# A change to a kernel

A Trainium2 kernel in raw Bass. Each change is traced through the code before it is run; then its result is given, and at the end why.

## The inputs

From the reference program:

~~~python
D_MODEL = 1024
BATCH = 1
SEQ = 256
DEPTH = 2
CHUNK = 64
N_META = 16
Q_BLOCK = 128
PAD = Q_BLOCK - N_META
N_A_LAYERS = DEPTH // 2
N_B_LAYERS = DEPTH - N_A_LAYERS
RMS_EPS = 1e-6
GN_EPS = 1e-5
ROPE_THETA = 10000.0
MASK_VALUE = -1e30
RET_HEADS = 4
RET_QK_DIM = D_MODEL // RET_HEADS
RET_V_DIM = 2 * D_MODEL // RET_HEADS
RET_IN = 2 * RET_HEADS * RET_QK_DIM + 2 * RET_HEADS * RET_V_DIM
MLA_HEADS = 8
MLA_NOPE = 128
MLA_ROPE = 64
MLA_V = 128
MLA_Q_RANK = 768
MLA_KV_RANK = 512
FFN_HIDDEN = ((8 * D_MODEL + 3 * 256 - 1) // (3 * 256)) * 256
DEPTH_2 = 1
H_A = 8
HD_A = 64
W_A = H_A * HD_A
MOBA_BLOCK = 256
MOBA_TOPK = 3
Q_CHUNK = 64
NUM_BUCKETS = 32
MAX_EXACT = NUM_BUCKETS // 2
MAX_DISTANCE = 128
H_B = 4
HD_B = 128
W_B = H_B * HD_B
CONV_K = 4
DN_CHUNK = 64
N_GROUPS = 4
EXPERTS_PER_GROUP = 8
TOPK_IN_GROUP = 2
D_FF_EXPERT = 256
D_IN = 3 * W_A + 4 * W_B + 2 * H_B + 2 * D_MODEL
N_MOD = 6
EPS = 1e-6
NEG = -1e30
_drawn_inputs = setup_inputs
def setup_inputs(seed=0):
    out = dict(first_inputs(seed))
    for name, value in second_inputs(seed + 1).items():
        if name != "x":
            out[name + "_2"] = value
    return out
def setup_inputs(seed=0):
    import zlib
    import numpy as np
    out = dict(_drawn_inputs(seed))
    spreads = {}
    factors = {'norm_mix_g': 3.749,
     'norm_ffn_g': 4.391,
     'ret_gn_g': 8.0,
     'mla_norm_kv_g': 8.0,
     'mla_kv_a_norm_g': 8.0,
     'mla_q_a_norm_g': 8.0,
     'rel_bias_2': 3.152,
     'final_norm_w_2': 7.78,
     'norm1_w_2': 8.0,
     'norm2_w_2': 4.781,
     'b_mod_2': 3.458,
     'onorm_w_2': 8.0,
     'b_rg_2': 8.0,
     'b_re_2': 23.304}
    for name, (base, spread) in spreads.items():
        noise = np.random.default_rng([zlib.crc32(name.encode()), seed]).standard_normal(out[name].shape)
        drawn = base * np.exp(spread * noise) if base else spread * noise
        out[name] = jnp.asarray(drawn.astype(out[name].dtype))
    for name, factor in factors.items():
        out[name] = (out[name] * factor).astype(out[name].dtype)
    return out
~~~

## The kernel

This version passes the check below. Parts that the changes do not touch are left out, as marked.

~~~python
import numpy as np
import concourse.bass as bass
from concourse import mybir
from concourse.alu_op_type import AluOpType as ALU
from contextlib import ExitStack
F32 = mybir.dt.float32
F32R = mybir.dt.float32r
I32 = mybir.dt.int32
ACT = mybir.ActivationFunctionType
AX = mybir.AxisListType
D = 1024
KD = 8
NMETA = 16
NX = 256
NT = NMETA + NX
HID = 2816
KH = HID // 128
# ... lines 18 to 20 left out
NRAW, NHI, NLO = 4, 3, 3
# ... lines 22 to 96 left out
DEC = (0, 272, 528)
# ... lines 98 to 102 left out
class Queue:
# ... lines 104 to 106 left out
        for tok in after:
# ... lines 108 to 113 left out
    def wait_one(self, sem, n):
        self.clock = max(self.clock, WHEN.get((sem.name, n), 0.0) + 0.08)
        if self.seen.get(sem.name, 0) < n:
# ... lines 117 to 154 left out
class Parts(list):
    def __init__(self, n, *lanes):
        super().__init__([None] * n)
        self.lanes = lanes
class Program:
# ... lines 160 to 164 left out
        self.bank = [ctx.enter_context(nc.psum_tensor(f"bank{i}", [128, 512], F32)) for i in range(8)]
# ... lines 166 to 171 left out
    def place(self, name, free, at, dtype=F32):
# ... lines 173 to 196 left out
    def a(self, out, in_, func, *after, scale=1.0, bias=None, accum=None):
        kw = {"scale": scale}
        if bias is not None:
            kw["bias"] = bias
        if accum is not None:
            kw["accum_out"] = accum
        self.table(func)
        return self.act.do(lambda e: e.activation(out, in_, func, **kw), *after,
                           cost=0.1 + width(out) * 0.00083 + 0.09 * (bias is not None) + 0.09 * (not isinstance(scale, float)))
# ... lines 206 to 210 left out
    def tt(self, q, out, x, y, op, *after):
        cost = 0.15 + width(out) * 0.0021 if q is self.pool else 0.065 + width(out) * 0.00104
        return q.do(lambda e: e.tensor_tensor(out, x, y, op), *after, cost=cost)
    def stt(self, q, out, x, s, y, op0, op1, *after):
        return q.do(lambda e: e.scalar_tensor_tensor(out=out, in0=x, scalar=s, in1=y, op0=op0, op1=op1), *after,
                    cost=0.065 + min(width(out), 64) * 0.001 + width(out) * 0.00104)
    def ts(self, q, out, x, s1, s2, op0, op1, *after):
        cost = 0.1 + width(out) * 0.0033 if q is self.pool else 0.065 + width(out) * 0.0009
        if s2 is None:
            return q.do(lambda e: e.tensor_scalar(out, x, s1, None, op0=op0), *after, cost=cost)
        return q.do(lambda e: e.tensor_scalar(out, x, s1, s2, op0=op0, op1=op1), *after, cost=cost)
# ... lines 222 to 225 left out
    def spawn(self, lane, *gens):
        for g in gens:
            self.lanes.setdefault(lane, []).append([g, None])
    def ready(self, lane):
# ... lines 230 to 232 left out
        need = gens[0][1]
        if callable(need):
            need = need()
# ... lines 236 to 240 left out
        got = next(gens[0][0], "end")
# ... lines 242 to 253 left out
        for _ in range(STEPS[self.phase]):
# ... lines 255 to 260 left out
    def need(self, given, *lanes):
        while not given():
            self.force(*lanes)
    def drain(self, *but):
        while any(v for k, v in self.lanes.items() if k not in but):
            self.force(*(k for k in self.lanes if k not in but))
# ... lines 267 to 296 left out
    def split_hi(self, c, half):
        if c < self.nchunk:
            free = self.pe_done[c - NHI] if c >= NHI else None
            w = slice(CW // 2 * half, CW // 2 * half + CW // 2)
            self.hi_done[c, half] = self.a(self.whi[c % NHI][:, w], self.raw[c % NRAW][:, w], ACT.Copy,
                                           self.raw_in[c, half], free)
    def split_lo(self, c, half):
        if c < self.nchunk:
            free = self.pe_done[c - NLO] if c >= NLO else None
            w = slice(CW // 2 * half, CW // 2 * half + CW // 2)
            self.lo_done[c, half] = self.tt(self.dve, self.wlo[c % NLO][:, w], self.raw[c % NRAW][:, w],
                                            self.whi[c % NHI][:, w].bitcast(F32), ALU.subtract,
                                            self.hi_done[c, half], free)
    def tile(self, bank, n, xhi, xlo, start, stop, *after, last=False):
        c, t = divmod(self.tile_at, CH)
        hi = self.whi[c % NHI][:, 128 * t:128 * t + 128]
        lo = self.wlo[c % NLO][:, 128 * t:128 * t + 128]
        out = self.bank[bank][:, 0:n]
        self.until(*after, self.lo_done[c, t // 8])
        self.mm(out, hi, xhi, start, False, *after, self.lo_done[c, t // 8])
        self.mm(out, hi, xlo, False, False)
        last = last or t == CH - 1
        tok = self.mm(out, lo, xhi, False, stop, last=last)
# ... lines 320 to 332 left out
    def wide(self, banks, x, done):
        for k in range(len(x)):
            hi, lo, tok = self.wanted(x, k)
# ... lines 336 to 339 left out
            for i, b in enumerate(banks):
                s = slice(128 * i, 128 * i + 128)
                self.until(tok, self.lo_done[c, t // 8])
                self.mm(self.bank[b][:, :], hi[:, s], wh, k == 0, False, tok, self.lo_done[c, t // 8],
                        self.bank_free[b] if k == 0 else None)
                self.mm(self.bank[b][:, :], lo[:, s], wh, False, False)
                got = self.mm(self.bank[b][:, :], hi[:, s], wl, False, end, last=True)
# ... lines 347 to 350 left out
    def group(self, bank, n, x, done):
        for k in range(len(x)):
            hi, lo, tok = self.wanted(x, k)
            end = k == len(x) - 1
            got = self.tile(bank, n, hi, lo, k == 0, end, self.bank_free[bank] if k == 0 else None, tok, last=end)
# ... lines 356 to 359 left out
    def wanted(self, x, k):
        while x[k] is None:
            self.force(*x.lanes)
        return x[k]
    def groups(self, banks, n, x, done, at=None):
        toks = []
        for k in range(len(x)):
            hi, lo, tok = self.wanted(x, k)
# ... lines 368 to 370 left out
            for b in banks:
                got = self.tile(b, n, hi, lo, k == 0, end, self.bank_free[b] if k == 0 else None, tok, last=end)
# ... lines 373 to 378 left out
        self.polls()
    def split(self, hi, lo, x, *after, q=None, g=None):
        q = q or self.dve
        if g is None:
            t = self.a(hi, x, ACT.Copy, *after)
# ... lines 384 to 389 stand in the diff
        self.k, self.last = 0, None
    def add(self, x, *after):
        p, n = self.p, self.n
        if self.k == 0:
            self.last = self.read = p.tt(p.pool, self.acc[:, 0:n], x, x, ALU.mult, *after)
        else:
            s = self.read = p.tt(p.pool, self.sq[:, 0:n], x, x, ALU.mult, *after, self.last)
            self.last = p.tt(p.pool, self.acc[:, 0:n], self.acc[:, 0:n], self.sq[:, 0:n], ALU.add, s)
        self.k += 1
    def fast(self, x, sqs, *after):
        p, n = self.p, self.n
        if self.k == 0:
            self.last = p.tt(p.pool, self.acc[:, 0:n], x, x, ALU.mult, *after)
            self.added = [None, None]
        else:
            i = self.k % 2
            s = p.tt(p.pool, sqs[i][:, 0:n], x, x, ALU.mult, *after, self.added[i])
            self.last = self.added[i] = p.tt(p.dve, self.acc[:, 0:n], self.acc[:, 0:n], sqs[i][:, 0:n], ALU.add, s,
                                             self.last)
        self.k += 1
    def finish(self, out, bank, given, tiles):
        p, n = self.p, self.n
        yield lambda: [self.last, p.cst_in] if self.k == tiles else None
        p.pe.wait(p.cst_in)
        cuts = TILES if n == NT else ((0, 128), (128, 256))
        w = len(cuts)
        c = p.columns(3 * w)
        v, t, r = c[:, 0:w], c[:, w:2 * w], c[:, 2 * w:3 * w]
        for i, (a, b) in enumerate(cuts):
            done = p.mm(p.bank[bank][:, i:i + 1], self.acc[:, a:a + 128], p.ones[:, 0:1], True, True, self.last,
                        p.bank_free[bank] if i == 0 else None, last=i == w - 1)
        x = p.ts(p.dve, v, p.bank[bank][:, 0:w], 1.0 / self.count, self.eps, ALU.mult, ALU.add, done)
        p.bank_free[bank] = [x]
        x = rsqrt(p, r, v, t, x)
        yield x
        y = spread(p, out, bank, r, cuts, x)
        given(done, y, r, x)
# ... lines 427 to 434 left out
def rsqrt(p, out, v, tmp, *after):
    d = p.dve
    t = p.ts(d, out.bitcast(I32), v.bitcast(I32), -0.5, float(0x5f3759df), ALU.mult, ALU.add, *after)
    t = p.tt(d, tmp, out, out, ALU.mult, t)
    t = p.tt(d, tmp, tmp, v, ALU.mult, t)
    t = p.stt(d, tmp, tmp, -10.0 / 3.0, tmp, ALU.add, ALU.mult, t)
    t = p.stt(d, out, tmp, 5.0, out, ALU.add, ALU.mult, t)
    t = p.tt(d, tmp, out, out, ALU.mult, t)
    t = p.stt(d, tmp, tmp, -27.0 / 1024.0, v, ALU.mult, ALU.mult, t)
    return p.stt(d, out, tmp, 0.5625, out, ALU.add, ALU.mult, t)
def layer0(p):
    io, dve, pool, bank, free = p.io, p.dve, p.pool, p.bank, p.bank_free
    at = p.scratch
    both = []
    for n, size in (("q1", NT), ("q2", NT), ("k1", NT), ("k2", NT)):
        pair = []
        for i in range(2):
            t, at = p.place(f"{n}_{i}", [size], at)
# ... lines 453 to 458 left out
    gm, at = p.place("gm", [2, NT], at)
# ... lines 460 to 476 left out
    sq, at = p.place("sq0", [NT], (at + 31) // 32 * 32)
# ... lines 478 to 487 left out
    x, R, acc = p.xa, p.R, p.acc
# ... lines 489 to 491 left out
    norm = Norm(p, p.acc, p.sq, NT, D, 1e-6)
    xs = []
    for k in range(KD):
        norm.fast(h[:, k, :], (p.sq, sq), hin[k])
        xs.append((x[0][:, k, :], x[1][:, k, :],
                   p.split(x[0][:, k, :], x[1][:, k, :], h[:, k, :], hin[k], p.vec_in, g=g[:, k:k + 1])))
# ... lines 498 to 506 left out
    def factor(done, rdone, r, tok):
        p.acc_free = done
# ... lines 509 to 519 left out
    def rope(hd, which, banks, ready):
# ... lines 521 to 529 left out
        free[banks[0]], free[banks[1]] = [c], [d]
        t1 = p.tt(pool, y1[:, :], r[0], r[1], ALU.subtract, a, b, free_y)
# ... lines 532 to 534 left out
    def attention(hd, box):
# ... lines 536 to 542 left out
        for j, (a, b) in enumerate(TILES):
            bk, col, i0, i1 = spots[j]
            out = bank[bk][0:b - a, col:col + i1 - i0]
            for d in range(2):
                t = p.mm(out, k[d][:, a:b], q[d][:, i0:i1], d == 0, d == 1, box["qk"],
                         free[bk] if col == 0 else None, last=d == 1)
# ... lines 549 to 551 left out
        for j, (a, b) in enumerate(TILES):
            bk, col, i0, i1 = spots[j]
            w = i1 - i0
            t = p.stt(dve, PT[0:b - a, DEC[j]:DEC[j] + w], bank[bk][0:b - a, col:col + w], box0["r"][0:b - a, j:j + 1],
# ... lines 556 to 558 left out
        free[4], free[5] = [pt[0]], [pt[1], pt[2]]
# ... lines 560 to 570 left out
        for j, (a, b) in enumerate(TILES):
            bk = (6, 7, 4)[j]
            t = p.a(vtok[0:b - a, j, :], bank[bk][0:b - a, :], ACT.Copy, sd[j], o_done)
# ... lines 574 to 580 left out
        for i, (a, b) in enumerate(TILES):
            bk = ob[i]
            for j in range(i + 1):
                ja, jb = TILES[j]
                col = DEC[j] + a - spots[j][2]
                t = p.mm(bank[bk][0:b - a, :], PT[0:jb - ja, col:col + b - a], vtok[0:jb - ja, j, :], j == 0, j == i,
# ... lines 587 to 594 left out
        t = p.ts(dve, v, mv[:, :, 1], 1e-5, None, ALU.add, None, tmv, z_done)
        t = rsqrt(p, rs[:, 1, :], v, rs[:, 2, :], t)
        t = p.stt(dve, rs[:, 3, :], mv[:, :, 0], -1.0, rs[:, 1, :], ALU.mult, ALU.mult, t)
        tn = []
        for i, (a, b) in enumerate(TILES):
            u = p.a(on[0:b - a, i, :], bank[ob[i]][0:b - a, :], ACT.Identity, t, z_done,
                    scale=rs[0:b - a, 1, i:i + 1], bias=rs[0:b - a, 3, i:i + 1])
# ... lines 602 to 604 left out
        for m in range(4):
            yield lambda: None if box["g"][m] is None else [*tn, box["g"][m]]
# ... lines 607 to 612 left out
            t = p.stt(dve, z, bank[bk][:, 0:NT], gn[:, f:f + 1], sg[:, m, :], ALU.mult, ALU.mult, t,
                      box["g"][m], zs[f - 2][2] if f >= 2 else None)
            free[bk] = [t]
            zs[f] = (zh[:, f, :], zl[:, f, :], p.split(zh[:, f, :], zl[:, f, :], z, t))
# ... lines 617 to 619 left out
    for hd in range(4):
        box = {"v": [None] * 4, "g": [None] * 4}
# ... lines 622 to 624 left out
        if hd == 0:
            p.groups([0, 1, 2, 3], NT, xs, [take] * 4)
            p.need(lambda: "C" in box0, "norm")
        for b in range(4):
            if hd:
                p.group(b, NT, xs, take)
# ... lines 631 to 633 left out
        if hd == 0:
            p.need(lambda: "Rtok" in box0, "norm")
        p.spawn("attention", attention(hd, box))
        p.need(lambda: past["v"] >= hd, "attention")
        for m in range(4):
            def evac_v(b, tok):
                t = p.a(vraw[:, b, :], bank[b][:, 0:NT], ACT.Copy, tok, vt_done)
                free[b] = [t]
                box["v"][b] = t
            p.group(m, NT, xs, evac_v)
        p.need(lambda: past["z"] >= hd, "attention")
        for m in range(4):
            def evac_g(b, tok):
                t = p.tt(dve, gm[:, b % 2, :], bank[b][:, 0:NT], R[:, :], ALU.mult, tok,
                         box["g"][b - 2] if b > 1 else box_g[b + 2])
                free[b] = [t]
                box["g"][b] = p.a(sg[:, b, :], gm[:, b % 2, :], ACT.Silu, t, z_done)
# ... lines 651 to 661 stand in the diff
        p.bank_free[b] = [t]
        norm.add(hm, t, p.acc_free)
# ... lines 664 to 670 stand in the diff
    return xs, norm
def ffn(p, xs, norm, n, c0, nexts, at):
    dve, pool, bank, free = p.dve, p.pool, p.bank, p.bank_free
    layer = p.layer
    th, at = p.place(f"th{layer}", [KH, n], at, F32R)
# ... lines 676 to 680 left out
    R = p.R[:, 0:n]
    ts = [None] * KH
    box = {}
    prod = [None] * KH
    def evac(m, which, b, tok):
        i = m % 2
        p.need(lambda: "R" in box, "norm")
        if which == 0:
            t = p.tt(dve, m1[:, i, :], bank[b][:, 0:n], R, ALU.mult, tok, box["R"], prod[m - 2] if m > 1 else None)
            free[b] = [t]
            box[m] = p.a(s1[:, i, :], m1[:, i, :], ACT.Silu, t)
        else:
            t = p.tt(dve, m3[:, i, :], bank[b][:, 0:n], R, ALU.mult, tok, prod[m - 2] if m > 1 else None)
            free[b] = [t]
            t = p.tt(pool, tp[:, i, :], s1[:, i, :], m3[:, i, :], ALU.mult, t, box[m],
                     ts[m - 2][2] if m > 1 else None)
            prod[m] = t
            ts[m] = (th[:, m, :], tl[:, m, :], p.split(th[:, m, :], tl[:, m, :], tp[:, i, :], t, q=pool))
    def factor(done, rdone, r, tok):
        p.acc_free, box["R"] = done, rdone
    p.spawn("norm", norm.finish(R, 6, factor, KD))
    p.groups([0, 1, 2, 3], n, xs, [lambda b, tok, i=i: evac(i // 2, i % 2, b, tok) for i in range(4)])
    b = 4
    mod = p.mod
    p.spawn("mod", mod.slabs())
    for i in range(4, 2 * KH):
        p.group(b, n, xs, lambda b, tok: evac(i // 2, i % 2, b, tok))
        b = (b + 1) % 6
    if nexts is None:
        mod.hurry = True
        p.need(lambda: mod.turned == 6, "mod")
        modulation_columns(p)
# ... lines 713 to 723 stand in the diff
    io, dve, pool, bank, free = p.io, p.dve, p.pool, p.bank, p.bank_free
    at = p.scratch
    ckvh, at = p.place("ckvh", [4, NT], at, F32R)
    ckvl, at = p.place("ckvl", [4, NT], at, F32R)
    cqh, at = p.place("cqh", [6, NX], at, F32R)
    cql, at = p.place("cql", [6, NX], at, F32R)
    ct, at = p.place("ct", [2, NT], at)
# ... lines 731 to 734 left out
    vr = ct
# ... lines 736 to 738 left out
    R2, at = p.place("R2", [NT], at)
# ... lines 740 to 743 left out
    pt0, _ = p.place("pt0", [2, NX], p.acc2_at)
# ... lines 745 to 754 left out
    R = p.R
    box = {}
    cs = []
    def factor(name):
        def given(done, rdone, r, tok):
            p.acc_free, box[name], box[name, "col"] = done, rdone, (r, tok)
# ... lines 761 to 776 stand in the diff
    def rope(out, b, n, c0, r, tok, *after):
        t = p.tt(dve, xr[:, 0:n], bank[b][:, 0:n], r, ALU.mult, tok, rope_state["x"], *after)
        free[b] = [t]
        rope_state["x"] = None
        def later():
            u = p.mm(bank[7][:, 0:n], perm, xr[:, 0:n], True, True, t, free[7], tab_in, last=True)
# ... lines 783 to 785 left out
            s = p.tt(pool, out, yr[:, 0, 0:n], yr[:, 1, 0:n], ALU.add, v, w)
            rope_state["x"], rope_state["y"] = [u, v], s
            return s
        return later
    pend = {}
# ... lines 791 to 810 stand in the diff
    vin = {}
    vfree = [None, None]
    vdone = {}
    vcount = [0]
    def values():
        for half in range(2):
            for hh in range(4):
                h = 4 * half + hh
                yield lambda: vin.get(h)
                for i, (a, b) in enumerate(TILES):
                    t = p.tr(bank[4 + i][0:b - a, 128 * hh:128 * hh + 128], vr[:, h % 2, a:b], p.ident, vin[h],
                             free[4 + i] if hh == 0 else None, last=i == 2 or hh == 3)
                    if hh == 3:
                        box[f"vt{i}"] = t
# ... lines 825 to 830 stand in the diff
                                scale=box["R2", "col"][0][0:b - a, i:i + 1])
                        free[4 + i] = [u]
# ... lines 833 to 839 stand in the diff
        free[b] = [vin[h]]
        if h == 0:
            p.spawn("values", values())
# ... lines 843 to 849 stand in the diff
        i2, r0 = h % 2, 64 * (h % 2)
        yield lambda: [qnd[h], knd[h], qrd[h // 2], box["kr"]] if (h // 4, 2) in vdone else None
        b = 4 + i2
        sc = bank[b]
        for (o, q0, n) in ((0, 0, 144), (144, 128, 272)):
# ... lines 855 to 859 left out
        for i, (o, n) in enumerate(((0, 144), (144, 272))):
            tm.append(p.dve.do(lambda e, o=o, n=n, i=i: e.tensor_tensor_reduce(
                out=sm[:, i2, o:o + n], in0=sc[:, o:o + n], in1=mask[:, o:o + n], scale=1.0, scalar=-3e38,
                op0=ALU.add, op1=ALU.max, accum_out=mx[:, i2, i:i + 1]), t, smf[i2]))
        free[b] = [tm[1]]
        t = p.ts(dve, mx[:, i2, 2:4], mx[:, i2, 0:2], -SC, None, ALU.mult, None, *tm)
        te = []
        for i, (o, n) in enumerate(((0, 144), (144, 272))):
            te.append(p.a(ex[:, i2, o:o + n], sm[:, i2, o:o + n], ACT.Exp, t, ptf[i2], scale=SC,
# ... lines 869 to 872 left out
        for i, (o, n) in enumerate(((0, 144), (144, 272))):
            tn.append(p.ts(dve, ex[:, i2, o:o + n], ex[:, i2, o:o + n], mx[:, i2, 6 + i:7 + i], None, ALU.mult,
# ... lines 875 to 882 left out
        a1 = p.a(pt1[:, i2, :], bank[6][:, 0:384], ACT.Copy, t, box.get(("pv", i2)))
        a0 = p.cp(dve, pt0[0:16, i2, :], bank[7][0:16, 0:NX], t, box.get(("pv", i2)))
        free[6], free[7] = [a1], [a0]
# ... lines 886 to 892 left out
        u = p.a(oh[:, h, :], sc[:, 0:256], ACT.Copy, t)
        w = p.tt(dve, ol[:, h, :], sc[:, 0:256], oh[:, h, :].bitcast(F32), ALU.subtract, u)
        free[b] = [w]
        os_[h] = (oh[:, h, :], ol[:, h, :], w)
    for pr in range(4):
        b0 = 0
# ... lines 899 to 904 stand in the diff
        def evac_qr(b, tok):
            p.need(lambda: "R3" in box, "norm")
            pend["qr"] = rope(qr[:, pr, :], b, NX, NMETA, R3[:, :], tok, box["R3"])
        p.group(2, NX, cq, evac_qr)
        for e in range(2):
            def evac_qn(b, tok):
                h = 2 * pr + e
                if e == 0:
                    qrd[pr] = pend["qr"]()
                qnd[h] = p.tt(dve, qn[:, h, :], bank[b][:, 0:NX], R3[:, :], ALU.mult, tok, box["R3"])
                free[b] = [qnd[h]]
            p.group((3, 0)[e], NX, cq, evac_qn)
# ... lines 917 to 923 stand in the diff
        self.p, self.step, self.limit = p, 0, MOD0
        self.bufs = []
        for i in range(4):
            t, at = p.place(f"wm{i}", [CW // 2], at)
            self.bufs.append(t)
        self.out, at = p.place("msb", [512], at)
        self.ring = Ring(p.sp, [p.sem(f"s_wm{i}") for i in range(4)])
        self.inn, self.free, self.summed = {}, {}, None
        self.turned, self.hurry = 0, False
    def load(self, i):
        if i < self.limit and i not in self.inn:
            r, k = divmod(i, 8)
            c = r % 2 * (CW // 2)
            self.inn[i] = self.ring.load(i % 4, self.bufs[i % 4][:, :], self.p.io["wm"][r // 2 * 8 + k][:, c:c + CW // 2],
                                         self.free.get(i - 4), self.p.scratch_free)
# ... lines 939 to 944 left out
    def slabs(self):
        p = self.p
        bank = p.bank[7]
        while self.step < self.limit:
# ... lines 949 to 953 left out
            for c in (slice(0, 512), slice(512, 1024)):
                if k == 0:
                    t = p.a(w[:, c], w[:, c], ACT.Copy, self.inn[i], self.silu, scale=s)
                else:
                    t = p.stt(p.dve, w[:, c], w[:, c], s, prev[:, c], ALU.mult, ALU.add, self.inn[i], self.silu,
# ... lines 959 to 965 left out
            if k == 7:
# ... lines 967 to 972 left out
                if r % 2:
                    t = p.a(self.out[:, :], bank[:, :], ACT.Copy, t)
# ... lines 975 to 986 left out
def bias_table(p, at):
# ... lines 988 to 994 left out
    t = p.stt(p.dve, row[0:8, :], p.bank[7][0:8, 0:384], 8.0, rb[0:8, 392:776], ALU.mult, ALU.add, t)
    p.bank_free[7] = [t]
    skew = p.io["skew"]
    src = row[0:8, :].unsqueeze(1).to_broadcast([8, 128, 384])
    p.skewed = s.load(2, bass.AP(tensor=skew.tensor, offset=0, ap=[[128 * 385, 8], [385, 128], [1, 384]]), src, t)
    p.outs.append(p.skewed)
# ... lines 1001 to 1019 stand in the diff
    return xs, xd, na, nb
def modulation_columns(p):
    m = p.modc
    hi, lo = p.xd
    t = p.ts(p.dve, p.fa[:, :], m[:, 8:16], 1.0, None, ALU.add, None, *p.mod_done)
    t = p.tt(p.dve, p.a1[:, :], p.fa[:, :], p.g("norm1"), ALU.mult, t)
    u = p.tt(p.dve, p.fa[:, :], p.a1[:, :], p.g("final_g"), ALU.mult, t)
    t = p.ts(p.dve, p.a2[:, :], m[:, 32:40], 1.0, None, ALU.add, None)
    t = p.tt(p.dve, p.a2[:, :], p.a2[:, :], p.g("norm2"), ALU.mult, t)
    v = p.ts(p.dve, p.g1h[:, :], m[:, 16:24], 0.5, None, ALU.mult, None)
    p.fab_done = [t, u, v]
    def shift(*after):
        two = m[:, 0:8].unsqueeze(2).to_broadcast([128, 8, 2])
        w = p.a(hi[:, :, NX:NX + 2], two, ACT.Copy, *p.mod_done, *after)
        return p.tt(p.dve, lo[:, :, NX:NX + 2], two, hi[:, :, NX:NX + 2].bitcast(F32), ALU.subtract, w)
    p.shift = shift
def block2(p, xs, xd, na, nb):
    io, dve, pool, bank, free = p.io, p.dve, p.pool, p.bank, p.bank_free
# ... lines 1038 to 1048 left out
    Bm, ct = p.place("Bm", [2, 4, 128], c0)
    y_at = ct
    Y, ct = p.place("Y", [2, 4, 128], ct)
    d_at = ct
    DD, ct = p.place("DD", [512], ct)
    masks, ct = p.place("masks", [1024], ct)
    assert ct <= at
    ss, at = p.place("ss", [2, NX], at)
    eg, at = p.place("eg", [2, 512], at)
    oss, _ = p.place("oss", [2, 2, NX], at - 4096)
# ... lines 1059 to 1064 left out
    bias, _ = p.place("bias", [8, NX], s0)
    vat, _ = p.place("vat", [2, 512], y_at)
    sm, ct = p.place("sma", [2, 384], d_at)
    pt, ct = p.place("pta", [2, 384], ct)
    yah, _ = p.place("yah", [4, NX], s0 + 12288, F32R)
    yal, _ = p.place("yal", [4, NX], s0 + 16384, F32R)
    ybh, _ = p.place("ybh", [4, NX], vf_at, F32R)
    ybl, _ = p.place("ybl", [4, NX], s0 + 8192, F32R)
    bas, _ = p.place("bas", [NX], p.xa_at + 16 * NX * 4)
    gates, _ = p.place("gates", [16, NX], p.xa_at)
# ... lines 1075 to 1085 left out
    box = {}
    R, Rp = rr[:, 0:NX], rr[:, NX:2 * NX]
    def factors():
        yield lambda: [na.last, nb.last] if nb.k == KD else None
        o = bank[7]
        for i, acc in enumerate((p.acc2, p.acc2, p.acc, p.acc)):
            d = p.mm(o[:, i:i + 1], acc[:, 128 * (i % 2):128 * (i % 2) + 128], p.ones[:, 0:1], True, True, na.last,
                     nb.last, free[7] if i == 0 else None, last=i == 3)
        p.acc_free = d
        c = p.columns(12)
        v, w, r = c[:, 0:4], c[:, 4:8], c[:, 8:12]
        a = p.ts(dve, v[:, 2:4], o[:, 2:4], 1.0 / D, 1e-6, ALU.mult, ALU.add, d)
        b = p.ts(dve, v[:, 0:2], o[:, 0:2], 1.0 / D, None, ALU.mult, None)
        free[7] = [b]
        a = p.stt(dve, v[:, 0:2], v[:, 2:4], 1e-6, v[:, 0:2], ALU.mult, ALU.add, a, b)
# ... lines 1101 to 1105 left out
        box["RR"] = p.cp(dve, Rp, o[:, 0:NX], d, start)
        box["R"] = p.cp(dve, R, o[:, NX:2 * NX])
        free[7] = [box["R"]]
    p.spawn("norm", factors())
# ... lines 1110 to 1115 left out
    def convolve(kind, i, e, x):
# ... lines 1117 to 1121 left out
        yield [x, t.get(("sd", s))]
        y = p.a(out, u[:, 0:NX], ACT.Copy, x, start, scale=w(0))
        z = p.tt(pool, sd[:, s, :], u[:, 1:1 + NX], w(1).to_broadcast([128, NX]), ALU.mult, x, t.get(("sd", s)), start)
        z = p.tt(pool, out, out, sd[:, s, :], ALU.add, y, z)
        yield z
        z = p.stt(dve, out, u[:, 2:2 + NX], w(2), out, ALU.mult, ALU.add, z)
        z = t["pad", e] = p.stt(dve, out, u[:, 3:3 + NX], w(3), out, ALU.mult, ALU.add, z)
        y = p.a(sd[:, s, :], out, ACT.Tanh, z, scale=0.5)
        yield y
        z = p.stt(dve, out, sd[:, s, :], 1.0, out, ALU.add, ALU.mult, y, start)
# ... lines 1132 to 1134 left out
    def evac_conv(kind, i, b, tok, first=False):
        e, n = turn[0] % 8, turn[0]
        turn[0] += 1
        if first:
            p.need(lambda: "RR" in box, "norm")
        p.need(lambda: done[0] >= n - 7, "conv0", "conv1", "conv2", "conv3")
        out = pad[:, e, 3:3 + NX]
        if first:
            c = tk[:, 20, n:n + 1]
            x = p.cp(dve, c, bank[b][:, NX:NX + 1], tok, start)
            y = p.tt(dve, out, bank[b][:, 0:NX], Rp, ALU.mult, tok, box["RR"], zero, t.get(("pad", e)))
            free[b] = [y]
            x = p.a(out, out, ACT.Identity, x, y, bias=c)
        else:
            x = p.a(out, bank[b][:, 0:NX], ACT.Copy, tok, zero, t.get(("pad", e)))
            free[b] = [x]
        p.spawn("conv%d" % (e % 4), convolve(kind, i, e, x))
    p.spawn("norms", d.normalise(0), d.normalise(1))
    p.spawn("scalars", d.scalars())
    for i in range(2):
        p.spawn(f"d{i}", d.tokens(i), d.matrices(i), d.inverse(i))
    p.spawn("scan", d.scan())
    p.groups([0, 1, 2, 3], NX + 2, xs, [lambda b, tok, i=i: evac_conv(0, i, b, tok, True) for i in range(4)])
    h1 = Parts(KD, "h10", "h11")
# ... lines 1159 to 1167 stand in the diff
            y = p.a(h1h[:, k, :], tmp[:, i, :], ACT.Identity, x, bias=p.modc[:, k:k + 1])
            yield y
            y = p.stt(dve, h1l[:, k, :], tmp[:, i, :], p.modc[:, k:k + 1], h1h[:, k, :].bitcast(F32), ALU.add,
                      ALU.subtract, y)
        else:
            x = p.tt(pool, tmp[:, i, :], p.h[:, k, NMETA:NT], Rp, ALU.mult, *after)
            yield x
            y = p.a(tmp[:, 2, :], tmp[:, i, :], ACT.Identity, x, box.get(("sf", 2)), scale=p.a1[:, k:k + 1],
                    bias=p.modc[:, k:k + 1])
            x = y
            y = p.a(h1h[:, k, :], tmp[:, 2, :], ACT.Copy, y)
            yield y
            y = box["sf", 2] = p.tt(dve, h1l[:, k, :], tmp[:, 2, :], h1h[:, k, :].bitcast(F32), ALU.subtract, y)
        box["x", k], box["sf", i] = x, y
        h1[k] = (h1h[:, k, :], h1l[:, k, :], y)
    for k in range(KD):
        p.spawn("h1%d" % (k % 2), materialise(k))
    for i in range(4):
        p.group((4, 5, 0, 1)[i], NX + 2, xs, lambda b, tok: evac_conv(2, i, b, tok, True))
    p.phase = 5
    x = p.a(wbah[:, :], wba[:, :], ACT.Copy, win)
    tw = p.tt(dve, wbal[:, :], wba[:, :], wbah[:, :].bitcast(F32), ALU.subtract, x)
# ... lines 1190 to 1192 left out
    for k in range(KD):
        hi, lo, tok = p.wanted(h1, k)
        p.mm(out, wbah[:, 8 * k:8 * k + 8], hi, k == 0, False, tok, tw, free[0])
        p.mm(out, wbah[:, 8 * k:8 * k + 8], lo, False, False)
        x = p.mm(out, wbal[:, 8 * k:8 * k + 8], hi, False, k == 7, last=k == 7)
    x = p.a(bas[0:8, :], out, ACT.Copy, x)
    free[0] = [x]
# ... lines 1200 to 1202 left out
    p.xx = [p.tt(pool, p.h[:, k, NMETA:NT], p.h[:, k, NMETA:NT], R, ALU.mult, xd[k], box["x", k], box["R"])
            for k in range(KD)]
# ... lines 1205 to 1209 left out
    def evac_z(i, b, tok):
        z = p.a(zs[:, i, :], bank[b][:, 0:NX], ACT.Tanh, tok, start, scale=0.5)
        t["z", i] = p.stt(dve, zs[:, i, :], zs[:, i, :], 1.0, bank[b][:, 0:NX], ALU.add, ALU.mult, z)
        free[b] = [t["z", i]]
# ... lines 1214 to 1216 left out
    def evac_gate(i, b, tok):
        gt[i] = p.a(gates[:, i, :], bank[b][:, 0:NX], ACT.Tanh, tok, scale=0.5)
        free[b] = [gt[i]]
# ... lines 1220 to 1227 left out
    ya = Parts(4, "moba0", "moba1")
    p.spawn("bias", load_bias())
    for e in range(2):
        p.spawn(f"moba{e}", moba(p, e, d, qa, ka, vat, bias, sm, mx, pt, yah, yal, ya, dn))
    def evac_qk(key, dst, b, tok):
        dn[key] = free[b] = p.a(dst, bank[b][:, 0:NX], ACT.Copy, tok, start)
        free[b] = [dn[key]]
# ... lines 1235 to 1237 left out
    def evac_va(i, b, tok):
        p.need(lambda: d.inverted() is not None, "d0", "d1")
        dn["v", i] = p.a(vat[:, i, :], bank[b][:, :], ACT.Copy, tok, d.inverted())
        free[b] = [dn["v", i]]
# ... lines 1242 to 1249 left out
    half, ms = {}, Parts(8, "ms")
    def evac_b(i, b, tok):
        g = gates[:, 8 + i, :]
        half[i] = p.stt(dve, g, g, 1.0, bank[b][:, 0:NX], ALU.add, ALU.mult, tok, gt[8 + i])
        free[b] = [half[i]]
    def evac_a(i, b, tok):
        g = gates[:, i, :]
        x = p.stt(dve, g, g, 1.0, bank[b][:, 0:NX], ALU.add, ALU.mult, tok, gt[i])
        free[b] = [x]
        x = p.tt(pool, g, g, gates[:, 8 + i, :], ALU.add, x, half[i])
        p.spawn("ms", cut(i, x))
    def cut(i, x):
        yield x
        x = p.a(mh[:, i, :], gates[:, i, :], ACT.Copy, x)
        yield x
        x = p.tt(dve, ml[:, i, :], gates[:, i, :], mh[:, i, :].bitcast(F32), ALU.subtract, x)
        ms[i] = (mh[:, i, :], ml[:, i, :], x)
# ... lines 1267 to 1270 left out
    p.drain("ms")
    return ms
def moba(p, e, d, qa, ka, vat, bias, sm, mx, pt, yah, yal, ya, dn):
    dve, bank, free = p.dve, p.bank, p.bank_free
# ... lines 1275 to 1277 left out
    for hp in range(4):
# ... lines 1279 to 1283 left out
        for i, (o, n) in enumerate(spans):
            tm.append(dve.do(lambda g, o=o, n=n, i=i, h=h: g.tensor_tensor_reduce(
                out=sm[:, e, o:o + n], in0=bank[b][:, o:o + n], in1=bias[:, h, 256 - n:256], scale=1.0,
                scalar=-3e38, op0=ALU.add, op1=ALU.max, accum_out=mx[:, e, i:i + 1]), t, dn["bias"], tr,
                d.inverted(), p.scratch_free))
        free[b] = [tm[1]]
# ... lines 1290 to 1305 left out
        free[b] = [ev]
# ... lines 1307 to 1312 left out
        free[b] = [w]
# ... lines 1314 to 1322 left out
class Delta:
# ... lines 1324 to 1330 left out
        dve, pool, bank, free, tk = p.dve, p.pool, p.bank, p.bank_free, m["tk"]
# ... lines 1332 to 1341 left out
        free[7] = [a2]
# ... lines 1343 to 1369 left out
        free[7], free[6] = [x0], [x1]
# ... lines 1371 to 1378 left out
    def normalise(self, which):
        p, m, t = self.p, self.m, self.t
        dve, pool, bank, free = p.dve, p.pool, p.bank, p.bank_free
        kq, ss = m["kq"], m["ss"]
        for pair in range(2):
# ... lines 1384 to 1391 left out
            col, x = self.lengths(b, ss, ds, 1.0, 4e-6)
# ... lines 1393 to 1405 left out
    def lengths(self, b, ss, ds, a, c):
# ... lines 1407 to 1410 left out
        col = p.columns(12)
# ... lines 1412 to 1425 left out
        dve, bank, free = p.dve, p.bank, p.bank_free
# ... lines 1427 to 1437 left out
        free[b] = [t["kd", i]]
# ... lines 1439 to 1444 left out
        free[b] = [t["vb", i]]
    def matrices(self, i):
        p, m, t = self.p, self.m, self.t
        dve, pool, bank, free = p.dve, p.pool, p.bank, p.bank_free
# ... lines 1449 to 1473 left out
        free[b4] = [b_]
        b_ = p.a(PT[:, i, :, :], PT[:, i, :, :], ACT.Exp, b_)
        a = p.tt(dve, m["N"][:, i, :, :], four(bank[b6][:, :]), DD, ALU.mult, a, y, p.scratch_free)
        free[b6] = [a]
# ... lines 1478 to 1485 left out
        free[b6] = [t["PT", i]]
# ... lines 1487 to 1490 left out
        free[b4] = [z]
# ... lines 1492 to 1494 left out
        dve, pool, bank, free = p.dve, p.pool, p.bank, p.bank_free
# ... lines 1496 to 1505 left out
        free[b4] = [b]
# ... lines 1507 to 1533 left out
        free[b4] = [t["U", i]]
        t["w", i] = p.cp(dve, Bm, four(bank[b6][:, :]), y)
        free[b6] = [t["w", i]]
    def scan(self):
        p, m, t = self.p, self.m, self.t
        dve, pool, bank, free = p.dve, p.pool, p.bank, p.bank_free
# ... lines 1540 to 1581 left out
    def output(self, pr):
        p, m, t = self.p, self.m, self.t
        dve, pool, bank, free = p.dve, p.pool, p.bank, p.bank_free
# ... lines 1585 to 1590 left out
        col, x = self.lengths(b4, s2, [s], 4.0 / 128, 4e-6)
# ... lines 1592 to 1594 left out
        free[b4] = [y]
# ... lines 1596 to 1602 left out
        free[b] = [d]
def router_in(p):
    p.wr, _ = p.place("wr6", [288], p.rv_at)
    p.c6, _ = p.place("c6", [200], p.xa_at + 16384)
# ... lines 1607 to 1611 left out
class Experts:
# ... lines 1613 to 1623 left out
        self.xr, _ = p.place("xr6", [4, NX], p.acc2_at)
# ... lines 1625 to 1635 left out
        self.hi, A = p.place("tokhi", [2, 1024], A, F32R)
        self.lo, A = p.place("toklo", [2, 1024], A, F32R)
# ... lines 1638 to 1645 left out
        self.xs, _ = p.place("xs6", [1024], A)
# ... lines 1647 to 1668 left out
    def project(self, ms):
        p = self.p
        io, dve, pool, bank, free = p.io, p.dve, p.pool, p.bank, p.bank_free
# ... lines 1672 to 1677 left out
        for _ in range(8):
            self.load(("up",), *up)
        norm = Norm(p, p.acc, p.sq, NX, D, 1e-6)
# ... lines 1681 to 1696 left out
        def evac(m, b, tok):
            hm = p.h[:, m, NMETA:NT]
# ... lines 1699 to 1707 left out
        free[7] = [self.cb]
        p.groups([0, 1, 2, 3], NX, ms, [lambda b, tok, m=m: evac(m, b, tok) for m in range(4)])
        gone = p.now()
        for _ in range(2):
# ... lines 1712 to 1721 left out
        self.norm = norm
# ... lines 1723 to 1725 left out
    def route(self):
        p, v = self.p, self.v
        dve, pool, bank, free = p.dve, p.pool, p.bank, p.bank_free
        L = self.rt
# ... lines 1730 to 1736 left out
        free[4] = [a]
# ... lines 1738 to 1784 left out
        free[4] = [self.pos]
        self.split = [l0, l1]
# ... lines 1787 to 1805 left out
    def run(self):
        p, v = self.p, self.v
        dve, pool, bank, free = p.dve, p.pool, p.bank, p.bank_free
# ... lines 1809 to 1819 left out
        def gather(q, ks):
            i = q % 2
            for k in ks:
# ... lines 1823 to 1828 left out
                if k % 2:
                    for j in (k - 1, k):
# ... lines 1831 to 1834 left out
                        else:
                            y = p.a(self.XT[:, j, :], o, ACT.Identity, x, reader.get("XT"),
                                    scale=p.a2[:, j:j + 1], bias=p.modc[:, 24 + j:25 + j])
# ... lines 1838 to 1965 left out
    def ask(self):
        p, flag = self.p, self.iflag
        self.count = {}
        def read(name, e):
# ... lines 1970 to 1972 left out
    def rest(self):
        p = self.p
        main = (p.pe, p.act, p.dve, p.pool, p.sp)
        names = ("pe", "act", "dve", "pool", "sp")
        ends = p.now()
        loads = list(self.inn.values())
        p.pe, p.act, p.dve, p.pool, p.sp = (Queue(p.sem("s_rest_" + n)) for n in names)
        kept = [list(f) for f in p.bank_free]
        self.dense(ends, loads)
        inner = (p.pe, p.act, p.dve, p.pool, p.sp)
        p.pe, p.act, p.dve, p.pool, p.sp = main
        p.bank_free[:] = kept
        for name, q, r in zip(names, main, inner):
            def branch(e, name=name, r=r):
                with e.If(self.count[name] > 64):
                    r.run(e)
            q.silent(branch)
    def dense(self, ends, loads):
        p, v = self.p, self.v
        dve, pool, bank, free = p.dve, p.pool, p.bank, p.bank_free
        w = [s[0] for s in self.slots]
        h2, xs, wq = w[6], w[7], v("L")[:, 0:64]
# ... lines 1995 to 2031 left out
    def tail(self):
        p, v = self.p, self.v
        io, dve, pool, bank, free = p.io, p.dve, p.pool, p.bank, p.bank_free
# ... lines 2035 to 2041 left out
        sq = []
        xs = {}
# ... lines 2044 to 2062 left out
def program(nc, io, dump=None):
    with ExitStack() as ctx:
# ... lines 2065 to 2075 left out
        p.xd, dt = [], p.xa_at
# ... lines 2077 to 2082 left out
        p.cact, p.modc, p.fa = small[:, 0:8], small[:, 8:56], small[:, 56:64]
        p.a1, p.a2, p.g1h = small[:, 64:72], small[:, 72:80], small[:, 80:88]
        p.acc2_at = at
        p.acc2, at = p.place("acc2", [NX], at)
        p.sq2, at = p.place("sq2", [NX], at)
        p.R2, at = p.place("Rp", [NX], at)
        p.R, at = p.place("R", [NT], at)
        p.rv_at = at
        at += 288 * 4
        p.col, at = p.place("col", [48], at)
        p.col_at = 0
        p.acc, at = p.place("acc", [NT], at)
        p.sq, at = p.place("sq", [NT], at)
        p.ident, p.ones, p.sel4 = cst[:, 0:128], cst[:, 128:256], cst[:, 256:260]
        p.scratch = at
        p.acc_free = None
# ... lines 2099 to 2109 left out
        xs, norm = layer0(p)
# ... lines 2111 to 2115 left out
        xs, norm = ffn(p, xs, norm, NT, 0, [(p.xa, "norm_mix1", NMETA), (p.xb, "norm_kv", 0)], p.scratch)
# ... lines 2117 to 2119 left out
        xs, norm = layer1(p, xs[0], xs[1], norm)
# ... lines 2121 to 2124 left out
        xs, xd, na, nb = ffn(p, xs, norm, NX, NMETA, None, p.scratch)
# ... lines 2126 to 2138 left out
        def _(e):
            p.sp.run(e)
        @block.tensor
        def _(e):
            p.pe.run(e)
        @block.scalar
        def _(e):
            p.act.run(e)
        @block.vector
        def _(e):
            p.dve.run(e)
        @block.gpsimd
        def _(e):
# ... lines 2152 to 2279 left out
    got = _run(nc, [arrays], core_ids=[0]).results[0]["y"]
    return got.reshape(1, NX, D)
~~~

## The check

Each version is built for the chip and then run in the instruction-level simulator with its race detector on. The run must end, and the outputs must be finite and agree with the reference within bounds. A version can fail by a data race, a semaphore race, a deadlock, NaN or inf, wrong values, a read of memory that it has not written, or a refusal by the build. The simulator fills memory that was never written with NaN and refuses most reads of bytes that still belong to an earlier tile.

## Change 1, to the kernel above

~~~diff
--- before.py
+++ after.py
@@ -384,6 +384,18 @@
             return self.tt(q, lo, x, hi.bitcast(F32), ALU.subtract, t)
         t = self.a(hi, x, ACT.Copy, *after, scale=g)
         return self.stt(self.dve, lo, x, g, hi.bitcast(F32), ALU.mult, ALU.subtract, t)
+    def cut(self, parts, k, hi, lo, x, *after, g=None, then=None):
+        t = self.a(hi, x, ACT.Copy, *after, scale=1.0 if g is None else g)
+        def rest():
+            yield t
+            if g is None:
+                u = self.tt(self.dve, lo, x, hi.bitcast(F32), ALU.subtract, t)
+            else:
+                u = self.stt(self.dve, lo, x, g, hi.bitcast(F32), ALU.mult, ALU.subtract, t)
+            parts[k] = (hi, lo, u)
+            if then:
+                then(u)
+        self.spawn("lo", rest())
 class Norm:
     def __init__(self, p, acc, sq, n, count, eps):
         self.p, self.acc, self.sq, self.n, self.count, self.eps = p, acc, sq, n, count, eps
@@ -651,11 +663,11 @@
             p.group(m, NT, xs, evac_g)
         box_g = box["g"]
     xs, norm = residual(p, zs, NT, 0, [(p.xa, "norm_ffn0", 0)])
-    p.drain()
+    p.drain("lo")
     return xs[0], norm
 def residual(p, x, n, c0, nexts):
     norm = Norm(p, p.acc, p.sq, n, D, 1e-6)
-    xs = [[] for _ in nexts]
+    xs = [Parts(KD, "lo") for _ in nexts]
     def evac(m, b, tok):
         hm = p.h[:, m, c0:c0 + n]
         t = p.tt(p.dve, hm, p.bank[b][:, 0:n], hm, ALU.add, tok, p.h_in[m])
@@ -664,7 +676,7 @@
         for i, ((hi, lo), g, skip) in enumerate(nexts):
             gm = p.g(g)[:, m:m + 1]
             hk, lk = hi[:, m, 0:n - skip], lo[:, m, 0:n - skip]
-            xs[i].append((hk, lk, p.split(hk, lk, hm[:, skip:n], t, g=gm)))
+            p.cut(xs[i], m, hk, lk, hm[:, skip:n], t, g=gm)
     p.groups([0, 1, 2, 3], n, x, [lambda b, tok, m=m: evac(m, b, tok) for m in range(4)])
     for m in range(4, 8):
         p.group(m % 4, n, x, lambda b, tok: evac(m, b, tok))
@@ -713,11 +725,12 @@
         p.acc_free = [p.acc_free]
         sh = p.shift()
         xs, xd, na, nb = final_residual(p, ts)
+        p.need(lambda: xs[0], "lo")
         xs[0] = (xs[0][0], xs[0][1], [xs[0][2], sh])
         return xs, xd, na, nb
     out = residual(p, ts, n, c0, nexts)
     mod.hurry = True
-    p.drain()
+    p.drain("lo")
     mod.hurry = False
     return out
 def layer1(p, xq, xkv, norm):
@@ -761,16 +774,17 @@
         return given
     p.spawn("norm", norm.finish(R[:, :], 7, factor("R"), KD))
     norm2 = Norm(p, p.acc, p.sq, NT, 512, 1e-6)
-    ckv, cq = [], []
+    ckv, cq = Parts(4, "lo"), Parts(6, "lo")
     def evac_kva(m, b, tok):
         i = m % 2
         p.need(lambda: "R" in box, "norm")
-        t = p.tt(dve, ct[:, i, :], bank[b][:, 0:NT], R[:, :], ALU.mult, tok, box["R"], cs[m - 2] if m > 1 else None)
+        p.need(lambda: m < 2 or ckv[m - 2], "lo")
+        t = p.tt(dve, ct[:, i, :], bank[b][:, 0:NT], R[:, :], ALU.mult, tok, box["R"],
+                 [ckv[m - 2][2], cs[m - 2]] if m > 1 else None)
         free[b] = [t]
         norm2.add(ct[:, i, :], t, p.acc_free)
-        u = p.split(ckvh[:, m, :], ckvl[:, m, :], ct[:, i, :], t, g=p.g("kv_a_g")[:, m:m + 1])
-        cs.append([u, norm2.read])
-        ckv.append((ckvh[:, m, :], ckvl[:, m, :], u))
+        cs.append(norm2.read)
+        p.cut(ckv, m, ckvh[:, m, :], ckvl[:, m, :], ct[:, i, :], t, g=p.g("kv_a_g")[:, m:m + 1])
     p.groups([0, 1, 2, 3], NT, xkv, [lambda b, tok, m=m: evac_kva(m, b, tok) for m in range(4)])
     p.spawn("norm", norm2.finish(R2[:, :], 6, factor("R2"), 4))
     rope_state = {"x": None, "y": None}
@@ -791,20 +805,20 @@
     def evac_kr(b, tok):
         pend["kr"] = rope(kr[:, :], b, NT, 0, R[:, :], tok, tab_in)
     p.group(4, NT, xkv, evac_kr)
-    norm3 = Norm(p, p.acc, p.sq, NX, 768, 1e-6)
+    norm3 = Norm(p, p.acc2, p.sq2, NX, 768, 1e-6)
     cs3 = []
     def evac_qa(m, b, tok):
         if m == 0:
-            p.need(lambda: "R2" in box, "norm")
             box["kr"] = pend["kr"]()
         i = m % 2
-        t = p.tt(dve, ct[:, i, 0:NX], bank[b][:, 0:NX], R[:, NMETA:NT], ALU.mult, tok,
+        x = lambda: ckv[m + 2] if m < 2 else cq[m - 2]
+        p.need(x, "lo")
+        t = p.tt(dve, ct[:, i, 0:NX], bank[b][:, 0:NX], R[:, NMETA:NT], ALU.mult, tok, x()[2],
                  cs[m + 2] if m < 2 else cs3[m - 2])
         free[b] = [t]
-        norm3.add(ct[:, i, 0:NX], t, p.acc_free)
-        u = p.split(cqh[:, m, :], cql[:, m, :], ct[:, i, 0:NX], t, g=p.g("q_a_g")[:, m:m + 1])
-        cs3.append([u, norm3.read])
-        cq.append((cqh[:, m, :], cql[:, m, :], u))
+        norm3.add(ct[:, i, 0:NX], t)
+        cs3.append(norm3.read)
+        p.cut(cq, m, cqh[:, m, :], cql[:, m, :], ct[:, i, 0:NX], t, g=p.g("q_a_g")[:, m:m + 1])
     for m in range(6):
         p.group(m % 4, NX, xq, lambda b, tok: evac_qa(m, b, tok))
     p.spawn("norm", norm3.finish(R3[:, :], 7, factor("R3"), 6))
@@ -825,6 +839,7 @@
                 vfree[h % 2] = t
                 vcount[0] = h + 1
                 if hh == 3:
+                    p.need(lambda: ("R2", "col") in box, "norm")
                     for i, (a, b) in enumerate(TILES):
                         u = p.a(vt[0:b - a, i, 512 * half:512 * half + 512], bank[4 + i][0:b - a, :], ACT.Copy,
                                 box[f"vt{i}"], box["R2", "col"][1],
@@ -833,7 +848,8 @@
                         vdone[half, i] = u
     def evac_v(h, b, tok):
         if h < 2:
-            vfree[h] = cs3[4 + h]
+            p.need(lambda: cq[4 + h], "lo")
+            vfree[h] = [cs3[4 + h], cq[4 + h][2]]
         if h > 1:
             p.need(lambda: vcount[0] > h - 2, "values")
         vin[h] = p.a(vr[:, h % 2, :], bank[b][:, 0:NT], ACT.Copy, tok, vfree[h % 2])
@@ -843,7 +859,7 @@
     for h in range(8):
         p.group(h % 4, NT, ckv, lambda b, tok: evac_v(h, b, tok))
     knd, qnd, qrd = {}, {}, {}
-    os_ = [None] * 8
+    os_ = Parts(8, "even", "odd")
     ptf = [None, None]
     smf = [None, None]
     def attend(h):
@@ -899,6 +915,7 @@
         for e in range(2):
             def evac_kn(b, tok):
                 h = 2 * pr + e
+                p.need(lambda: "R2" in box, "norm")
                 knd[h] = p.tt(dve, kn[:, h, :], bank[b][:, 0:NT], R2[:, :], ALU.mult, tok, box["R2"])
                 free[b] = [knd[h]]
             p.group(e, NT, ckv, evac_kn)
@@ -917,7 +934,7 @@
         p.spawn("even", attend(2 * pr))
         p.spawn("odd", attend(2 * pr + 1))
     xs, norm = residual(p, os_, NX, NMETA, [(p.xa, "norm_ffn1", 0)])
-    p.drain()
+    p.drain("lo")
     return xs[0], norm
 class Modulation:
     def __init__(self, p, at):
@@ -1001,19 +1018,20 @@
 def final_residual(p, ts):
     n = NX
     na, nb = Norm(p, p.acc, p.sq, n, D, 1e-6), Norm(p, p.acc2, p.sq2, n, D, 1e-6)
-    xs = []
-    xd = []
+    xs, xd = Parts(KD, "lo"), [None] * KD
     hi, lo = p.xd
     def evac(m, b, tok):
         hm = p.h[:, m, NMETA:NT]
         t = p.tt(p.dve, hm, p.bank[b][:, 0:n], hm, ALU.add, tok)
         p.bank_free[b] = [t]
         na.add(hm, t, p.acc_free)
-        u = p.split(hi[:, m, 0:n], lo[:, m, 0:n], hm, t, p.fab_done, g=p.fa[:, m:m + 1])
-        xs.append((hi[:, m, :], lo[:, m, :], u))
-        t = p.ts(p.dve, hm, hm, p.g("final_g")[:, m:m + 1], None, ALU.mult, None, u, na.read)
-        nb.add(hm, t, p.acc_free)
-        xd.append(t)
+        read = na.read
+        def then(u):
+            xs[m] = (hi[:, m, :], lo[:, m, :], u)
+            t = p.ts(p.dve, hm, hm, p.g("final_g")[:, m:m + 1], None, ALU.mult, None, u, read)
+            nb.add(hm, t, p.acc_free)
+            xd[m] = t
+        p.cut(xs, m, hi[:, m, 0:n], lo[:, m, 0:n], hm, t, p.fab_done, g=p.fa[:, m:m + 1], then=then)
     p.groups([0, 1, 2, 3], n, ts, [lambda b, tok, m=m: evac(m, b, tok) for m in range(4)])
     for m in range(4, 8):
         p.group(m % 4, n, ts, lambda b, tok: evac(m, b, tok))
@@ -1159,9 +1177,8 @@
     tmp, _ = p.place("h1tmp", [3, NX], s0)
     def materialise(k):
         i = k % 2
-        after = [xd[k], box.get(("sf", i)), start]
-        yield lambda: after + [box["RR"]] if "RR" in box else None
-        after.append(box["RR"])
+        yield lambda: [box["RR"], xd[k]] if "RR" in box and xd[k] else None
+        after = [xd[k], box.get(("sf", i)), start, box["RR"]]
         if i:
             x = p.stt(dve, tmp[:, i, :], p.h[:, k, NMETA:NT], p.a1[:, k:k + 1], Rp, ALU.mult, ALU.mult, *after)
             yield x
~~~

### Trace

1. The hunks, in diff order.
 - `Program.cut`: ACT writes `hi` at once. A generator on lane `"lo"` later writes `lo` on VectorE, fills `parts[k]`, and calls `then`.
 - `layer0`: `p.drain("lo")`. `residual`: `Parts(KD, "lo")` and `p.cut` into `p.xa`/`p.xb`.
 - `ffn`: `p.need(lambda: xs[0], "lo")` and `p.drain("lo")`.
 - `layer1`, kv part: `ckv`, `cq` become `Parts`; `cs` holds only the Pool read token; two `ct` slots.
 - `layer1`, q part: `norm3` moves to `acc2`/`sq2`, without `p.acc_free`; the early need of `"R2"` goes.
 - `values`, `evac_v`, `evac_kn`: new needs on `"norm"` and `"lo"`; `os_` becomes `Parts`; another `drain("lo")`.
 - `final_residual`: `xs`, `xd` filled late through `then`. `materialise`: gated on `xd[k]`.

2. `cut` itself. `t = self.a(hi, x, ...)` carries `*after`, and the VectorE op waits `t`, so it also follows `after`. Scale is 1.0 or a [128,1] column, as in `split`, and the operands are `split`'s own. Only the issue point of `lo` moves. `parts[k]` and `then(u)` come in the same step, with no yield between, so whoever sees `parts[k]` also sees the effect of `then`.

3. Can a consumer meet `None`? `wanted` runs `while x[k] is None: self.force(*x.lanes)`, and every new list has lanes. For k = 0, 3 and 7 of `residual`, evac has already spawned the generator before the next stage asks for it. The `"lo"` lane is first-in first-out and yields only existing tokens, so forcing always progresses. `os_` with lanes `"even"`, `"odd"` forces the attention generators, whose banks are `4 + i2`, 6 and 7, not the open banks 0 to 3 of `groups`. This closes for the `"lo"` lists; `attend` also waits for `vdone`, which the `"values"` lane fills.

4. Leftover `"lo"` work after `drain("lo")`: it reads `p.h` and writes `p.xa` or `p.xb`. Could `p.h` change first? The next write of `hm` in `residual` waits the matmul token `tok`. That matmul descends from matmuls that waited the `lo` tokens. The overwrite of old `lo` bytes is ordered because `t` of `evac` follows a PE result later than every earlier read; the Trainium skill's TensorE page says matmuls complete in program order. Closed for the printed buffers; where `p.xb` is placed is left out.

5. The `ct` slots. `evac_kva`: m=0 and 1 have no wait; m=2 needs `ckv[0]` and waits `[ckv[0][2], cs[0]]`; m=3 takes index 1. The first is the `lo` token, after the ACT read; the second is the Pool read. `evac_qa` m=0: `x()` is `ckv[2]`, slot 0, with `cs[2]`; m=1 takes 3; m=2 takes `cq[0]`, `cs3[0]`; m=5 takes `cq[3]`, `cs3[3]`. Slot parity matches each time. `vr = ct`: `evac_v` h=0 waits `cs3[4]` and `cq[4][2]`, slot 0; h=1 index 5, slot 1. All three readers are covered. Nested lists as tokens already occurred in `box`/`cs` lists, such as `[*tn, ...]` and `[xs[0][2], sh]`.

6. `norm3` in `acc2`/`sq2`. `add` at k=0 writes `acc` by a multiply, so nothing is read unwritten; k≥1 waits `self.last`. Who else owns those bytes? `pt0` is `[2, NX]` at `p.acc2_at`: 2 × 256 × 4 = 2048 bytes, exactly `acc2` and `sq2`. Does `pt0` overwrite a live accumulator? Its copy follows scores, which wait `qnd[h]`, which waits `box["R3"]`, which follows the PE read of `acc2` in `finish`; the Pool reads of `sq2` precede `self.last`. Closed. No printed line uses `acc2` before `layer1`, so the dropped `p.acc_free` guards nothing there. Later `nb` writes `acc2` with `p.acc_free` from the last ffn norm, a PE token after all PV matmuls.

7. Ordering of `p.acc`. `norm2` still accumulates there; `evac_kva` needs `"R"` first, so `p.acc_free` is that `done`. The two finishes share lane `"norm"`, so `norm2`'s comes before `norm3`'s. At `residual`, `p.acc_free` is `norm3`'s `done`, later on PE than `norm2`'s read of `acc`. Closed.

8. Bank 6. `norm2.finish(R2[:, :], 6, ...)` writes bank 6 in two parts with a yield between. `values` transposes into `bank[4 + i]`, i=2 being bank 6, and asks for `("R2", "col")` only at hh == 3, after writing columns of bank 6. Could `finish` still be open then? If so, its `spread` would overwrite transposed V. `values` starts after `vin[0]`: after the kr group (8 k tiles), six q groups (48 k tiles) and the first V group. `norm2.last` needs only four evacuations and seven Pool ops of about 0.15 + 272 × 0.0021 = 0.72 us, about 5 us. The later q groups have 3 matmuls per tile, about 144 of 256 columns, and `polls` runs lanes when ready. The lane should finish well before V; the exact poll rule is left out. So this is an unforced order with wide room, not a failure.

9. Removed need at `evac_qa` m=0: readers of `R2` are `evac_kn` (new need) and `values` (new need). `force("norm")` inside the `values` generator advances only the `"norm"` generators, so it does not re-enter itself. Column slots are allocated in the same order as before. Closed.

10. `final_residual`. `read = na.read` is captured per m, before the next `add`. In `then`, the in-place scaling of `hm` waits `u` (ACT and VectorE reads done) and `read` (Pool). `nb.add` runs in m order because `"lo"` is in order. `factors` waits for `nb.k == KD`. The first `evac_conv` needs `"RR"`; by then `wanted` has produced all eight `xs`, so `nb.k` is 8 and the lane can move. `xs[0]` is present when `[xs[0][2], sh]` is built.

11. `materialise` yields until `"RR"` and `xd[k]` exist, then builds `after` afresh; `box.get(("sf", i))` is now read at resume. Lane `h1{i}` serialises k, k+2, and `("sf", i)` is set by the previous one. For even k, `("sf", 2)` is also its own. `p.xx` reads `xd[k]` after `wanted(h1, k)`, so none is `None`. Closed.

12. Forecast. No certain fault is found. The riskiest new access is bank 6, shared by `values` and the unforced `norm2.finish`; nothing printed forces it, but six q groups stand between. The `ct` reuse closes by `p.need(x, "lo")`, and `pt0` over `acc2` by `box["R3"]`. The version is expected to pass.

Verdict before the run: it passes the check (chance of passing: 79 in 100).

### Result

The version passed the check.

## Why change 1 passed

A near version was refused by the build:

~~~text
AssertionError: matmul output free dimension mismatch: expected 256 (rhs free dimension), but got 258
  line 2157, in program: @block.tensor
  line 2159, in _: p.pe.run(e)
  line 132, in run: item(e)
  line 187, in <lambda>: f = lambda e: e.matmul(out, lhsT, rhs, start=start, stop=stop)
~~~

From that version to this one:

~~~diff
--- before.py
+++ after.py
@@ -1028,4 +1028,5 @@
         read = na.read
         def then(u):
+            xs[m] = (hi[:, m, :], lo[:, m, :], u)
             t = p.ts(p.dve, hm, hm, p.g("final_g")[:, m:m + 1], None, ALU.mult, None, u, read)
             nb.add(hm, t, p.acc_free)
~~~

The easiest break is the width of the first norm's operands in `final_residual`. `cut` receives `hi[:, m, 0:n]` with n = NX = 256 and stores that slice itself: `parts[k] = (hi, lo, u)`. The next stage asks for more columns: `p.groups([0, 1, 2, 3], NX + 2, xs, ...)`, so `tile` forms `out = self.bank[bank][:, 0:n]` with n = 258 and feeds the stored operand as the right-hand side. The two extra columns are the ones `p.shift` writes, `hi[:, :, NX:NX + 2]`, and `evac_conv` reads column `NX` for its bias.

The line `xs[m] = (hi[:, m, :], lo[:, m, :], u)` in `then` replaces the narrow tuple with the whole row. `cut` calls `then(u)` right after the store, with no `yield` between, so no consumer sees the 256-wide tuple. In `ffn`, `p.need(lambda: xs[0], "lo")` forces the lane until that wide entry is there, and the next line adds `sh` to its token.

The near version lacks just that line. Its message, "expected 256 (rhs free dimension), but got 258", is that mismatch in `e.matmul`. The rule comes from the message. Before the change, `xs.append((hi[:, m, :], lo[:, m, :], u))` gave the full row.

On a chip. No chip run of this version is shown, and a pass in the simulator leaves that open.

The trace in hindsight. The forecast was right, but no step tested the width the near version broke. Step 2 found that "`parts[k]` and `then(u)` come in the same step", which protects the wide tuple, and step 10 placed `xs[0]`; neither compared 256 with 258.

Step 3 is false in "every new list has lanes": `xd` is `[None] * KD`, a plain list, guarded by the test in `materialise`. Step 5's example `[*tn, ...]` is unpacked, not nested.

Step 8 rests on the left-out poll rule; its counts, seven Pool ops and 144 matmuls, hold. The pass settles that bank 6 gave no fault in this built order, not that the printed code forces it. Step 9's column order rests on lines left out.

To carry over. When a shared helper starts storing the operand slices it was passed, compare each stored width with the width its consumer's matmul requests, and check that any wider replacement is made before a consumer can see the entry.
